# A change to a kernel

A Trainium2 kernel in Tile. Each change is traced through the code before it is run; then its result is given, and at the end why.

## The inputs

From the reference program:

~~~python
D_MODEL = 1024
BATCH = 1
SEQ = 1024
DEPTH = 1
DEC_BATCH = 8
DEC_SEQ = 4
PAST_LEN = 4096
PAGE_SIZE = 128
GDN_HEADS = 8
GDN_DK = 64
GDN_DV = 64
GDN_CONV = 4
GDN_CHUNK = 64
GDN_QK_DIM = GDN_HEADS * GDN_DK
GDN_V_DIM = GDN_HEADS * GDN_DV
GDN_CONV_DIM = 2 * GDN_QK_DIM + GDN_V_DIM
MLA_HEADS = 8
MLA_NOPE = 64
MLA_ROPE = 32
MLA_V = 64
MLA_KV_RANK = 128
MLA_Q_DIM = MLA_HEADS * (MLA_NOPE + MLA_ROPE)
ROPE_THETA = 10000.0
ATTN_Q_BLOCK = 128
MIX_WIDTH = GDN_V_DIM + MLA_HEADS * MLA_V
IN_SPLITS = (GDN_CONV_DIM, GDN_V_DIM, GDN_HEADS, GDN_HEADS, MLA_Q_DIM, MLA_KV_RANK, MLA_ROPE)
IN_DIM = sum(IN_SPLITS)
D_FF = 2816
N_MOD = 9
NORM_EPS = 1e-6
kernel_name = "hybrid_gdn_mla_macaron_adaln_step"
~~~

The reference program's inputs, by name, type and shape:

~~~text
x_prompt: float32 [1, 1024, 1024]
x_sample: float32 [8, 4, 1024]
cache_ckv: float32 [1, 320, 128, 128]
cache_krope: float32 [1, 320, 128, 32]
state_conv: float32 [1, 8, 3, 1536]
state_gdn: float32 [1, 8, 8, 64, 64]
page_table: int32 [8, 32]
c_prompt: float32 [1, 1024]
c_sample: float32 [8, 1024]
ada_w: float32 [1, 1024, 9216]
ada_b: float32 [1, 9216]
norm_ffn1: float32 [1, 1024]
ffn1_wi: float32 [1, 1024, 5632]
ffn1_wo: float32 [1, 2816, 1024]
norm_mix: float32 [1, 1024]
w_in: float32 [1, 1024, 2992]
gdn_conv_w: float32 [1, 4, 1536]
gdn_a_log: float32 [1, 8]
gdn_dt_bias: float32 [1, 8]
gdn_norm: float32 [1, 64]
mla_qn_norm: float32 [1, 64]
mla_qr_norm: float32 [1, 32]
mla_ckv_norm: float32 [1, 128]
mla_kr_norm: float32 [1, 32]
mla_kn_norm: float32 [1, 64]
mla_w_uk: float32 [1, 128, 8, 64]
mla_w_uv: float32 [1, 128, 8, 64]
w_out: float32 [1, 1024, 1024]
norm_ffn2: float32 [1, 1024]
ffn2_wi: float32 [1, 1024, 5632]
ffn2_wo: float32 [1, 2816, 1024]
~~~

## The kernel

This version passes the check below. Parts that the changes do not touch are left out, as marked.

~~~python
from contextlib import ExitStack
import numpy as np
import concourse.bass as bass
import concourse.tile as tile
from concourse import mybir
F32 = mybir.dt.float32
F32R = mybir.dt.float32r
I32 = mybir.dt.int32
AF = mybir.ActivationFunctionType
ALU = mybir.AluOpType
AX = mybir.AxisListType
PSUM = bass.MemoryType.PSUM
DRAM = bass.MemoryType.DRAM
P = 128
D = 1024
KT = D // P
NP = 1024
NSEQ = 8
NQ = 4
NS = NSEQ * NQ
NT = NP + NS
NB = 3
BW = NT // NB
NTL = 9
NMOD = 9
NROW = 1 + NSEQ
EPS = 1e-6
H = 8
PAST = 4096
CH = 2
ORDER = "k0 k1 m0 m1 m2 k2 k3 c0 I0 m3 m4 m5 F0 q0 q1 q2 q3 v0 v1 v2 v3 z0 z1 z2 z3"
PSQ = 3
# ... lines 33 to 38 stand in the diff
class Banks:
    def __init__(self, **pools):
        self.pools = pools
    def tile(self, shape, dtype, tag, name):
        return self.pools[tag].tile(shape, dtype, tag=tag, name=name)
class Kernel:
    def __init__(self, tc, ins, outs, dbg=None):
        self.tc, self.nc, self.i, self.o = tc, tc.nc, ins, outs
# ... lines 47 to 50 left out
    def pool(self, name, **kw):
        return self.ctx.enter_context(self.tc.tile_pool(reuse_waits="tile", name=name, **kw))
    def split(self, raw, shape, lo_eng=None):
# ... lines 54 to 56 left out
        nc.scalar.copy(hi, raw)
# ... lines 58 to 61 left out
    def load_cols(self, w, c0, n):
        raw = self.wraw.tile([P, KT, P], F32, tag="wraw", name="wraw")
        self.nc.sync.dma_start(out=raw[:, :, :n], in_=w[:, c0:c0 + n].rearrange("(k p) c -> p k c", p=P))
        return raw
    def load_rows(self, w, r0):
        raw = self.wraw.tile([P, D], F32, tag="wraw", name="wraw")
        self.nc.sync.dma_start(out=raw, in_=w[r0:r0 + P, :])
        return raw
    def mm3(self, out, whi, wlo, ahi, alo, first, last):
# ... lines 71 to 73 left out
        nc.tensor.matmul(out, wlo, ahi, start=False, stop=last)
# ... lines 75 to 86 left out
    def weights(self):
        e = ExitStack()
        self.wraw = e.enter_context(self.tc.tile_pool(reuse_waits="tile", name="wraw", bufs=3))
        self.wsp = e.enter_context(self.tc.tile_pool(reuse_waits="tile", name="wsp", bufs=1))
        return e
    def residents(self):
        e = ExitStack()
        xp = e.enter_context(self.tc.tile_pool(reuse_waits="tile", name="xp", bufs=1, side="right"))
# ... lines 95 to 97 left out
        return tp.tile(shape, F32, tag="r", name=name, bufs=self.rbufs)
    def segs(self, c0, n):
        out, at = [], c0
        while at < c0 + n:
            b = at // BW
            m = min((b + 1) * BW, c0 + n) - at
            out.append((b, at - b * BW, m, at - c0))
# ... lines 105 to 152 left out
    def ada(self, m0, nm, tp, ps, tag, bufs=0):
# ... lines 154 to 156 left out
        for j in range(2 * nm):
            c0 = m0 * D + j * 512
            for kp in range(4):
                raw = (tp.tile([P, 2, 512], F32, tag="adaw", name="adaw", bufs=bufs) if bufs
                       else self.wraw.tile([P, 2, 512], F32, tag="wraw", name="adaw"))
                nc.sync.dma_start(out=raw, in_=w[kp * 256:(kp + 1) * 256, c0:c0 + 512].rearrange("(k p) c -> p k c", p=P))
# ... lines 163 to 168 left out
        nc.scalar.copy(row[:np_], acc[:np_])
# ... lines 170 to 173 left out
        for j in range(2 * nm):
            m, k0 = m0 + j // 2, (j % 2) * 4
            nc.vector.tensor_tensor(out=self.modT[:, m, k0:k0 + 4, :], in0=pt[:, :, j, 0:NROW],
                                    in1=bias[:, m, k0:k0 + 4].unsqueeze(2).to_broadcast([P, 4, NROW]), op=ALU.add)
        for m in range(m0, m0 + nm):
# ... lines 179 to 188 left out
    def norm(self, mscale, mshift, tp, ps, between=None):
        nc = self.nc
        W = BW // 4
        ss = ps.tile([P, 512], F32, tag="C", name="ss")
# ... lines 193 to 211 left out
        for b in range(NB):
            x = self.xb[b]
            rb = ps.tile([P, 512], F32, tag="B" if b == 2 else "C", name="rb")
# ... lines 215 to 219 left out
            if n < BW:
# ... lines 221 to 226 left out
                nc.scalar.copy(hi[:, :, n:], t)
                nc.vector.tensor_tensor(out=lo[:, :, n:], in0=t, in1=f(hi[:, :, n:]), op=ALU.subtract)
            for k in range(KT):
# ... lines 230 to 233 left out
                if k in LOP:
                    nc.scalar.activation(t[:, :n], t[:, :n], AF.Identity, bias=sh)
                    nc.scalar.copy(hi[:, k, :n], t[:, :n])
# ... lines 237 to 241 left out
    def residual(self, b, d, m, ps, tp):
        nc = self.nc
        x = self.xb[b]
        n = BW if b < NB - 1 else BW - NS
        nc.vector.scalar_tensor_tensor(out=x[:, d, :n], in0=ps[:, :n], scalar=self.modT[:, m, d, 0:1], in1=x[:, d, :n],
                                       op0=ALU.mult, op1=ALU.add)
        if n < BW:
            t = tp.tile([P, NS], F32, tag="rt", name="rt", bufs=2)
# ... lines 250 to 256 stand in the diff
        def up(ff):
            gw = self.split(self.load_cols(wi, ff * P, P), (KT, P))
            uw = self.split(self.load_cols(wi, F + ff * P, P), (KT, P))
            res = []
            for b in range(NB):
                pg = ps.tile([P, 2, 512], F32, tag="A", name="pg")
                for g, (whi, wlo) in enumerate((gw, uw)):
                    for k in range(KT):
                        self.mm3(pg[:, g, :BW], whi[:, k, :], wlo[:, k, :], self.hhi[b][:, k, :], self.hlo[b][:, k, :], k == 0, k == KT - 1)
                    if g == 0:
                        hook(3.5)
                s = tp.tile([P, BW], F32, tag="fs", name="fs", bufs=2)
                nc.scalar.activation(s, pg[:, 0, :BW], AF.Silu)
                a = tp.tile([P, BW], F32, tag="fa", name="fa", bufs=2)
                nc.vector.tensor_tensor(out=a, in0=s, in1=pg[:, 1, :BW], op=ALU.mult)
                hl = tp.tile([P, 2, BW], F32R, tag="a", name="ahl", bufs=8)
                nc.scalar.copy(hl[:, 0], a)
                nc.vector.tensor_tensor(out=hl[:, 1], in0=a, in1=f(hl[:, 0]), op=ALU.subtract)
# ... lines 275 to 281 stand in the diff
                    po = ps.tile([P, 512], F32, tag="B", name="po")
                    for n, (ff, act) in enumerate(chunk):
                        self.mm3(po[:, :BW], ws[n][0][:, d * P:(d + 1) * P], ws[n][1][:, d * P:(d + 1) * P],
# ... lines 285 to 291 stand in the diff
        for c in chunks:
            cur = []
            for n, ff in enumerate(c):
                cur.append((ff, up(ff)))
# ... lines 296 to 305 stand in the diff
                for k in range(4):
                    nc.tensor.transpose(pt[:n, k, :], self.xb[b][:, 4 * g + k, cb:cb + n], self.ident)
                nc.vector.tensor_copy(yt[:n, 512 * g:512 * g + 512], pt[:n].rearrange("p a b -> p (a b)"))
            for r, m, p, t0 in parts:
                nc.sync.dma_start(out=self.rows_of(self.o["y_prompt"], self.o["y_sample"], p, t0, m), in_=yt[r:r + m])
    def key_tables(self, tp, ps, tag):
        nc, i = self.nc, self.i
# ... lines 313 to 331 left out
    def split_small(self, src, name, tmp, pool):
        nc = self.nc
        raw = tmp([P, 512], "sraw")
# ... lines 335 to 343 left out
    def proj_weights(self, eng=None):
# ... lines 345 to 347 left out
        m = sum(n for _, n in pieces)
        raw = self.wraw.tile([P, KT, P], F32, tag="wraw", name="wraw")
        at = 0
        for c0, n in pieces:
            nc.sync.dma_start(out=raw[:, :, at:at + n], in_=w[:, c0:c0 + n].rearrange("(k p) c -> p k c", p=P))
# ... lines 353 to 355 left out
        nc.scalar.copy(hi[:, :, :m], raw[:, :, :m])
        (eng or nc.gpsimd).tensor_tensor(out=lo[:, :, :m], in0=raw[:, :, :m], in1=f(hi[:, :, :m]), op=ALU.subtract)
        return hi, lo, m
    def proj(self, evac, ps, post=None):
        self.waiting.append((evac, post))
# ... lines 361 to 363 left out
        while self.worder and len(self.wready) < 3:
            self.wready.append(self.proj_weights())
        for b in range(NB):
            for (evac, post), (hi, lo, m) in zip(self.waiting, self.wready):
# ... lines 368 to 371 left out
                if b == NB - 1 and post is not None:
                    (self.active if n == 1 else self.held).append(post)
                if n == 1:
                    self.hook()
        del self.wready[:n]
        self.waiting = []
    def hook(self):
        done = object()
        for g in list(self.active):
            if next(g, done) is done:
                self.active.remove(g)
    def to_row(self, row):
        def evac(b, pp, m):
            self.nc.scalar.copy(row[:m, b * BW:(b + 1) * BW], pp[:m, :BW])
        return evac
    def to_tokens(self, row, m, ps, sink):
        nc = self.nc
        for t0, n, sz in ((0, 4, P), (4, 4, P), (8, 1, NS)):
            pt = ps.tile([P, 4, P], F32, tag="B", name="ptk")
            for t in range(n):
                c0 = (t0 + t) * P
                nc.tensor.transpose(pt[:sz, t, :m], row[:m, c0:c0 + sz], self.ident[:m, :m])
            sink(t0, n, sz, pt)
    def rsqrt(self, y, v, t):
        nc = self.nc
        nc.vector.tensor_scalar(y.bitcast(I32), v.bitcast(I32), -0.5, float(0x5f3759df), ALU.mult, ALU.add)
        for _ in range(3):
# ... lines 399 to 401 left out
    def pow_rs(self, out, ss, n, scale, tp, post=None, bufs=2):
# ... lines 403 to 412 left out
    def mixer_consts(self, mp, tp, ps):
# ... lines 414 to 418 left out
        self.convw = mp.tile([P, 4, 12], F32, name="convw")
        nc.vector.tensor_copy(self.convw, pt[:, 0, 0:48].rearrange("p (j m) -> p j m", m=12))
        st = tp.tile([24, 1536], F32, tag="stc", name="stc")
        nc.scalar.dma_start(out=st, in_=i["state_conv"][0].rearrange("s j c -> (s j) c"))
        self.stT = mp.tile([P, 12, 24], F32, name="stT")
        pt = ps.tile([P, 512], F32, tag="B", name="pt")
        for m in range(12):
# ... lines 426 to 431 stand in the diff
            setattr(self, nm, t)
        self.cpsel = mp.tile([P, 2, P], F32, name="cpsel")
        nc.vector.memset(self.cpsel, 0.0)
        for cp in range(2):
            nc.vector.memset(self.cpsel[cp * 64:cp * 64 + 64, cp, :], 1.0)
        self.g_q = mp.tile([P, 96], F32, name="g_q")
        for n, nm, d in ((0, "mla_qn_norm", 64), (64, "mla_qr_norm", 32)):
            nc.scalar.dma_start(out=self.g_q[:, n:n + d], in_=i[nm][0].rearrange("(o n) -> o n", o=1).to_broadcast([P, d]))
        self.g_ckv = self.bcast_load(mp, i["mla_ckv_norm"][0], P, "g_ckv")
        self.g_kr = self.bcast_load(mp, i["mla_kr_norm"][0], 32, "g_kr")
        self.g_kn = self.bcast_load(mp, i["mla_kn_norm"][0], 64, "g_kn")
        self.g_alog = self.bcast_load(mp, i["gdn_a_log"][0], H, "g_alog")
        self.g_dt = self.bcast_load(mp, i["gdn_dt_bias"][0], H, "g_dt")
    def gates(self, row, mp, tp, ps):
        nc = self.nc
        tb = mp.tile([P, NTL, 48], F32, name="tb")
# ... lines 448 to 453 left out
        sh = [P, NTL, H]
        new = lambda name: mp.tile(sh, F32, name=name)
# ... lines 456 to 478 left out
        al = mp.tile([P, H], F32, name="al")
# ... lines 480 to 488 left out
        self.gc = mp.tile([P, 8, H], F32, name="gc")
# ... lines 490 to 492 left out
        self.egc = mp.tile([P, 8, H], F32, name="egc")
# ... lines 494 to 496 left out
        self.ekd = mp.tile([P, 8, H], F32, name="ekd")
        nc.scalar.activation(self.ekd.rearrange("p t h -> p (t h)"), kd, AF.Exp)
        self.begc = mp.tile([P, 8, H], F32, name="begc")
        nc.vector.tensor_tensor(out=self.begc, in0=self.egc, in1=self.beta[:, 0:8, :], op=ALU.mult)
        self.eglS = mp.tile([P, 8, 2, 4], F32, name="eglS")
# ... lines 502 to 505 left out
        pb = ps.tile([P, 512], F32, tag="B", name="pb")
        bt = self.beta[:, 0:8, :].rearrange("p t h -> p (t h)")
        for cp in range(2):
            q = slice(cp * 64, cp * 64 + 64)
            nc.tensor.matmul(pb[q, 0:64], bt[q, :], self.ident[q, q], start=True, stop=True)
        nc.vector.tensor_copy(self.bi, pb[:, 0:64])
        nc.vector.tensor_copy(self.betaK, self.beta[:, 0:8, :])
        self.alpha = mp.tile([NS, H], F32, name="alpha")
# ... lines 514 to 516 left out
    def decay(self, m, mp, tp, ps):
# ... lines 518 to 542 left out
    def conv(self, m, tp, ps, post):
        nc = self.nc
        W = NP + 3 + 7 * NSEQ
        raw = self.r(tp, [P, W], "raw")
        sraw = raw[:, NP + 3:].rearrange("p (s r) -> p s r", r=7)
        def evac(b, pp, mm):
            n = BW if b < NB - 1 else BW - NS
            nc.scalar.copy(raw[:, 3 + b * BW:3 + b * BW + n], pp[:, :n])
            if n < BW:
                nc.scalar.copy(sraw[:, :, 3:7], pp[:, n:BW].rearrange("p (s q) -> p s q", q=NQ))
        self.proj(evac, ps, post(raw))
    def taps(self, m, raw, tp):
# ... lines 555 to 562 stand in the diff
        n = W - 3
        nc.scalar.activation(y[:, :n], raw[:, 0:n], AF.Copy, scale=self.convw[:, 0, m:m + 1])
        for j in range(1, 4):
            nc.vector.scalar_tensor_tensor(out=y[:, :n], in0=raw[:, j:j + n], scalar=self.convw[:, j, m:m + 1], in1=y[:, :n],
                                           op0=ALU.mult, op1=ALU.add)
        nc.scalar.activation(raw[:, :NP], y[:, :NP], AF.Silu)
        nc.scalar.activation(raw[:, NP:NT].rearrange("p (s q) -> p s q", q=NQ), y[:, NP + 3:W].rearrange("p (s r) -> p s r", r=7)[:, :, 0:4], AF.Silu)
        return raw, y
    def tok_l2(self, yt, post, tp, ps):
        nc = self.nc
        tok = self.r(tp, [P, NTL, 2, 64], "tok")
        ss = tp.tile([P, NTL * 2], F32, tag="tss", name="tss", bufs=2)
        nc.gpsimd.memset(ss[:, 16:18], 1.0)
        def sink(t0, n, sz, pt):
# ... lines 577 to 580 left out
            nc.scalar.copy(tok[:sz, t0:t0 + n].rearrange("p t r d -> p t (r d)"), pv)
        self.to_tokens(yt, P, ps, sink)
        rs = tp.tile([P, NTL * 2], F32, tag="trs", name="trs", bufs=2)
        self.pow_rs(rs, ss, NTL * 2, 1.0, tp, post)
# ... lines 585 to 594 left out
    def channels(self, tok, ps, out):
        nc = self.nc
        for g in range(2):
# ... lines 598 to 600 left out
            nc.scalar.copy(out[:, 512 * g:512 * (g + 1)], pt)
    def pair_products(self, lT, rT, dm, ps):
        nc = self.nc
        for r in range(2):
            pk = ps.tile([P, 8, 64], F32, tag="B", name="pk")
            q = slice(r * 64, r * 64 + 64)
            for t in range(8):
                for cp in range(2):
                    c0 = t * P + cp * 64
                    nc.tensor.matmul(pk[cp * 64:cp * 64 + 64, t, :], lT[q, c0:c0 + 64], rT[q, c0:c0 + 64], start=True, stop=True)
# ... lines 611 to 616 left out
    def dram(self):
        dp = self.pool("dram", bufs=1, space=DRAM)
# ... lines 619 to 622 left out
        self.qr_d = t("qr_d", [NTL, P, 768])
        self.v_d = t("v_d", [8, P, 512])
        self.a_d = t("a_d", [P, 8, H, 64])
        self.t_d = t("t_d", [P, 2, 32, 32])
        self.tn_d = t("tn_d", [P, 32, 32])
        self.smp_d = t("smp_d", [3, NQ, NSEQ, 512])
        self.smps_d = t("smps_d", [2, NQ, NSEQ, H])
        self.smpo_d = t("smpo_d", [NQ, NSEQ, 512])
        self.z_d = t("z_d", [4, P, NT])
# ... lines 632 to 646 stand in the diff
        dm = self.load_dm(m, tp)
        yield
        a = self.pair_products(kT, kT, dm, ps)
# ... lines 650 to 663 stand in the diff
        self.nc.sync.dma_start(out=kT, in_=self.kT_d[m])
        dm = self.load_dm(m, tp)
        yield
        self.channels(qd, ps, yt)
        self.nc.sync.dma_start(out=self.qd_d[m], in_=yt[:, :NP])
        yield
        self.to_dram(self.qk_d, m, self.pair_products(kT, qT, dm, ps))
    def load_dm(self, m, tp):
        dm = self.r(tp, [P, 8, 2, 64], "dml")
        self.nc.sync.dma_start(out=dm.rearrange("p t r i -> p (t r i)"), in_=self.dm_d[m])
        return dm
# ... lines 675 to 681 stand in the diff
                for r in range(2):
                    nc.vector.tensor_tensor(out=tok[:, t0:t0 + n, r, :], in0=pt[:, 0:n, r * 64:r * 64 + 64],
                                            in1=self.beta[:, t0:t0 + n, 2 * m + r].unsqueeze(2).to_broadcast([P, n, 64]), op=ALU.mult)
            else:
                nc.vector.tensor_copy(tok[:sz, 8].rearrange("p r d -> p (r d)"), pt[:sz, 0, :])
        self.to_tokens(yt, P, ps, sink)
        self.to_dram(self.vb_d, m, tok[:, 0:8])
        self.smp_out(2, m, tok)
    def invert(self, tp, rp):
        nc = self.nc
        M = tp.tile([P, 2, 32, 32], F32, name="M")
        low = self.r(rp, [P, 32, 32], "low")
        nc.sync.dma_start(out=low.rearrange("p a b -> p (a b)"), in_=self.i["k_low"].to_broadcast([P, 1024]))
        for b in range(2):
            for cp in range(2):
                r = cp * 64 + b * 32
                with nc.allow_non_contiguous_dma(reason="rows of 32 words"):
                    nc.sync.dma_start(out=M[cp * 64:cp * 64 + 64, b], in_=self.a_d[r:r + 32, :, :, b * 32:b * 32 + 32].rearrange("j t h i -> (t h) j i"))
        yield
        nc.gpsimd.tensor_tensor(out=M, in0=M, in1=self.bi.rearrange("p (b i) -> p b i", b=2).unsqueeze(2).to_broadcast([P, 2, 32, 32]), op=ALU.mult)
        yield
        yield
        for b in range(2):
            nc.gpsimd.memset(M[:, b].rearrange("p c i -> p (c i)")[:, 0::33], 1.0)
        for j in range(31):
            n, w = 31 - j, j + 1
            sh = [P, 2, n, w]
            t = tp.tile([P, 2 * n * w], F32, tag="inv", name="inv", bufs=1)
            tv = t.rearrange("p (b i c) -> p b i c", b=2, c=w)
            nc.vector.tensor_tensor(out=tv, in0=M[:, :, j, 0:w].unsqueeze(2).to_broadcast(sh), in1=M[:, :, j, j + 1:].unsqueeze(3).to_broadcast(sh), op=ALU.mult)
            nc.vector.tensor_tensor(out=M[:, :, j + 1:, 0:w], in0=M[:, :, j + 1:, 0:w], in1=tv, op=ALU.subtract)
            yield
        for b in range(2):
            X = self.r(rp, [P, 32, 32], "X")
            nc.gpsimd.tensor_tensor(out=X, in0=M[:, b].rearrange("p i c -> p c i"), in1=low.rearrange("p i c -> p c i"), op=ALU.mult)
            nc.sync.dma_start(out=self.t_d[:, b], in_=X)
            yield
        X = self.r(rp, [P, 32, 32], "X")
        nc.gpsimd.tensor_tensor(out=X, in0=M[:, 0], in1=low, op=ALU.mult)
        nc.sync.dma_start(out=self.tn_d, in_=X)
        yield
    def rope(self, r, n, out, tp, t0=0):
# ... lines 724 to 754 left out
        self.proj(self.to_row(row), ps, self.mla_q_post(m, row, tp, ps))
    def mla_q_post(self, m, row, tp, ps):
        nc = self.nc
        yield
        tok = self.r(tp, [P, NTL, P], "mqt")
        def sink(t0, n, sz, pt):
            nc.scalar.copy(tok[:sz, t0:t0 + n, :], pt[:sz, 0:n, :])
        self.to_tokens(row, P, ps, sink)
        nc.sync.dma_start(out=self.qr_d[0:8, :, m * P:(m + 1) * P].rearrange("t p c -> p t c"), in_=tok[:, 0:8])
        nc.sync.dma_start(out=self.qr_d[8, :NS, m * P:(m + 1) * P], in_=tok[:NS, 8])
    def mla_q_finish(self, t, rp, tp):
        nc = self.nc
        sz = P if t < 8 else NS
        q = self.r(rp, [P, 1, H, 96], "mq")
        if sz < P:
            nc.vector.memset(q, 0.0)
        qf = q.rearrange("p t h d -> p (t h d)")
        nc.sync.dma_start(out=qf[:sz], in_=self.qr_d[t, :sz])
        sq = self.r(rp, [P, H, 96], "mqs")
        nc.scalar.activation(sq, q[:, 0], AF.Square)
        ss = tp.tile([P, 3, 2, H], F32, tag="hs2", name="hs2", bufs=2)
        for n, (d0, d1) in enumerate(((0, 64), (64, 96))):
            nc.vector.tensor_reduce(out=ss[:, 0, n], in_=sq[:, :, d0:d1], axis=AX.X, op=ALU.add)
            nc.vector.tensor_scalar(ss[:, 0, n], ss[:, 0, n], 1.0 / (d1 - d0), EPS, ALU.mult, ALU.add)
        yield
        self.rsqrt(*(ss[:, n].rearrange("p a h -> p (a h)") for n in (1, 0, 2)))
        for n, (d0, d1) in enumerate(((0, 64), (64, 96))):
            nc.vector.tensor_tensor(out=q[:, 0, :, d0:d1], in0=q[:, 0, :, d0:d1], in1=ss[:, 1, n].unsqueeze(2).to_broadcast([P, H, d1 - d0]), op=ALU.mult)
        nc.gpsimd.tensor_tensor(out=q[:, 0], in0=q[:, 0], in1=self.g_q.unsqueeze(1).to_broadcast([P, H, 96]), op=ALU.mult)
        yield
        self.rope(q[:, :, :, 64:96], H, q[:, :, :, 64:96], tp, t)
        if sz == P:
            nc.sync.dma_start(out=self.qc_d[t], in_=qf)
        else:
            nc.gpsimd.tensor_copy(self.qs, q[:NS, 0])
        yield
    def mla_c(self, tp, mp, ps, rp):
        nc, o = self.nc, self.o
        row = self.r(rp, [P, NT], "ckr")
        self.proj(self.to_row(row), ps, self.mla_c_post(row, tp, mp, ps, rp))
    def mla_c_post(self, row, tp, mp, ps, rp):
        nc, o = self.nc, self.o
        yield
        c = self.r(rp, [P, NTL, 1, P], "ctok")
        nc.vector.memset(c[:, 8], 0.0)
        def sink(t0, n, sz, pt):
            nc.scalar.copy(c[:sz, t0:t0 + n, 0, :], pt[:sz, 0:n, :])
# ... lines 802 to 810 left out
        for t0, n, sz in ((0, 4, P), (4, 4, P), (8, 1, NS)):
# ... lines 812 to 815 left out
            nc.scalar.copy(self.cTh[:, t0 * P:t0 * P + w], pt[:, :w])
            nc.vector.tensor_tensor(out=self.cTl[:, t0 * P:t0 * P + w], in0=pt[:, :w], in1=f(self.cTh[:, t0 * P:t0 * P + w]), op=ALU.subtract)
            if t0 == 8:
                nc.scalar.copy(self.csT, pt[:, :NS])
# ... lines 820 to 822 left out
        self.kr = mp.tile([P, NTL, 1, 32], F32, name="kr")
# ... lines 824 to 828 left out
        for t in range(NTL):
# ... lines 830 to 841 left out
            if sz < P:
                nc.gpsimd.tensor_copy(self.rsn, rs[:NS])
                continue
# ... lines 845 to 847 left out
            nc.scalar.copy(v, pv)
# ... lines 849 to 852 left out
            nc.gpsimd.tensor_copy(kc[:, :, 64:96], self.kr[:, t, :, :].to_broadcast([P, H, 32]))
            nc.sync.dma_start(out=self.kc_d[t], in_=kc.rearrange("p h d -> p (h d)"))
    def proj_z(self, m, tp, ps):
        nc = self.nc
        zt = self.r(tp, [P, NT], "zt")
        self.proj(lambda b, pp, mm: nc.scalar.activation(zt[:, b * BW:(b + 1) * BW], pp[:, :BW], AF.Silu), ps)
        nc.sync.dma_start(out=self.z_d[m], in_=zt)
    def mixer_start(self):
        self.rbufs = 9
        self.wready, self.active, self.held = [], [], []
        self.waiting, self.together_n = [], 3
        first = {"k": 512, "q": 0, "v": 1024, "c": 2832, "m": 2064, "z": 1536}
        self.worder = [[(2048, 16), (2960, 32)]] + [[(first[t[0]] + int(t[1]) * P, P)] for t in ORDER.split() if t[0] in first]
        while len(self.wready) < 3:
            self.wready.append(self.proj_weights(WENG and self.nc.vector))
    def mixer_in(self):
        nc, tc = self.nc, self.tc
        order = ORDER.split()
        c = self.keep
        self.eglK = c.tile([P, 17, 4], F32, name="eglK")
        self.bi = c.tile([P, 64], F32, name="bi")
        self.betaK = c.tile([P, 8, H], F32, name="betaK")
        self.qs = c.tile([NS, H, 96], F32, name="qs")
        self.cs = c.tile([NS, P], F32, name="cs")
# ... lines 877 to 883 stand in the diff
                if t[0] == "k":
                    self.conv(4 + m, tp, ps, lambda raw: self.gdn_k(m, raw, tp, ps))
                elif t[0] == "q":
                    self.conv(m, tp, ps, lambda raw: self.gdn_q(m, raw, tp, ps))
                elif t[0] == "v":
                    self.conv(8 + m, tp, ps, lambda raw: self.gdn_v(m, raw, tp, ps))
                elif t[0] == "c":
                    self.mla_c(ml, mp, ps, tp)
                elif t[0] == "m":
                    self.mla_q(m, tp, ps)
                elif t[0] == "z":
                    self.proj_z(m, tp, ps)
                elif t[0] == "I":
                    self.active.append(self.invert(ml, tp))
                elif t[0] == "F":
                    self.active.append(self.in_turn([self.mla_q_finish(t, tp, ml) for t in range(NTL)]))
            with tc.tile_pool(reuse_waits="tile", name="tw0", bufs=1) as t0:
                row = self.r(tp, [P, NT], "bakr")
                self.proj(self.to_row(row), ps)
                start(order.pop(0), None)
                start(order.pop(0), None)
                self.mixer_consts(mp, t0, ps)
                self.active.append(self.in_turn([self.gates(row, mp, t0, ps)] + [self.decay(m, mp, tp, ps) for m in range(2)]))
                while order[0][0] == "m":
                    start(order.pop(0), None)
                while self.active:
                    self.hook()
            self.active = [self.in_turn([self.decay(m, mp, tp, ps) for m in range(2, 4)])] + self.held
            with tc.tile_pool(reuse_waits="tile", name="ml", bufs=1) as ml:
                self.wuv = self.split_small(self.i["mla_w_uv"][0].rearrange("r h d -> r (h d)"), "wuv", lambda s, nm: self.r(tp, s, nm), ml)
                for t in order:
# ... lines 915 to 918 left out
                        self.conv(m, tp, ps, lambda raw: self.gdn_q(m, raw, tp, ps))
                    elif t[0] == "v":
                        self.conv(8 + m, tp, ps, lambda raw: self.gdn_v(m, raw, tp, ps))
                    elif t[0] == "c":
                        self.mla_c(ml, mp, ps, tp)
                    elif t[0] == "m":
                        self.mla_q(m, tp, ps)
                    elif t[0] == "z":
                        self.proj_z(m, tp, ps)
                    elif t[0] == "I":
                        self.active.append(self.invert(ml, tp))
                    elif t[0] == "S":
                        self.active.append(self.gdn_sample(tp))
                    elif t[0] == "F":
                        self.active.append(self.in_turn([self.mla_q_finish(t, tp, ml) for t in range(NTL)]))
                nc.vector.tensor_copy(self.eglK[0:64, 0:16, :], self.eglS[0:64].rearrange("p t c q -> p (t c) q"))
                nc.vector.tensor_copy(self.eglK[64:P, 1:17, :], self.eglS[64:P].rearrange("p t c q -> p (t c) q"))
                while self.active:
                    self.hook()
                for g in range(3):
                    pt = ps.tile([P, 4, P], F32, tag="B", name="pnc")
                    for m in range(4):
                        nc.tensor.transpose(pt[:27, m, :], self.ncv[:, 4 * g + m, :], self.ident)
                    nv = self.r(tp, [27, 512], "ncvo")
                    nc.vector.tensor_copy(nv, pt[:27].rearrange("p m c -> p (m c)"))
# ... lines 944 to 949 stand in the diff
    def mix_tiles(self):
        self.mix = [self.hp.tile([P, KT, BW], F32, tag=f"hi{b}", name=f"mix{b}") for b in range(NB)]
    def mix_at(self, k, rows, c0, n):
        return [(self.mix[b][rows, k, cb:cb + m], off, m) for b, cb, m, off in self.segs(c0, n)]
    def mix_split(self, b, tp):
        nc = self.nc
        m = self.mix[b]
# ... lines 957 to 961 left out
        for k in range(0, KT, 2):
            nc.scalar.copy(hi[:, k:k + 2], m[:, k:k + 2])
            nc.vector.tensor_tensor(out=lo[:, k:k + 2], in0=m[:, k:k + 2], in1=f(hi[:, k:k + 2]), op=ALU.subtract)
        return hi, lo
    def gdn_out(self, o, sz, c0, tp, ps, tag):
# ... lines 967 to 981 left out
        nc.sync.dma_start(out=zt[:, :, :sz], in_=self.z_d[:, :, c0:c0 + sz].rearrange("m p c -> p m c"))
        for v, off, n in self.mix_at(slice(0, 4), slice(0, P), c0, sz):
            nc.vector.scalar_tensor_tensor(out=v, in0=pt[:, :, off:off + n], scalar=self.g_gdn, in1=zt[:, :, off:off + n], op0=ALU.mult, op1=ALU.mult)
    def scan_gen(self, tp, ps, tag):
        nc = self.nc
        S = tp.tile([P, 4, 64], F32, tag="S", name="S0", bufs=2)
# ... lines 988 to 990 left out
        def prep(T):
# ... lines 992 to 995 left out
            us = tp.tile([P, H, 32], F32, tag="sU", name="sU", bufs=1)
# ... lines 997 to 1006 left out
            for cp in range(2):
# ... lines 1008 to 1011 left out
                nc.vector.scalar_tensor_tensor(out=us[r1], in0=pU[r1], scalar=-1.0, in1=self.betaK[r1, T, :].unsqueeze(2).to_broadcast([32, H, 32]), op0=ALU.mult, op1=ALU.mult)
                for h in range(H):
                    nc.tensor.matmul(pV[r0, h, :], us[r1, h, :], tt[r1, h, 32:64], start=True, stop=True)
                nc.scalar.copy(tt[r0, :, 32:64], pV[r0])
# ... lines 1016 to 1021 left out
            for cp in range(2):
# ... lines 1023 to 1025 left out
                nc.scalar.copy(d["w"][:, cp], pw)
# ... lines 1027 to 1030 left out
            for cp in range(2):
                for hp in range(2):
# ... lines 1033 to 1035 left out
                    nc.scalar.copy(st[s][half(cp)], pu[half(cp)].rearrange("p (q r) d -> p q r d", r=2)[:, :, hp, :])
# ... lines 1037 to 1039 left out
        for s in range(17):
# ... lines 1041 to 1053 left out
            last = S
            S = tp.tile([P, 4, 64], F32, tag="S", name="S", bufs=2)
            srows = allp or half(act[0][0])
            if not allp:
                other = half(1 - act[0][0])
                nc.vector.tensor_copy(S[other], last[other])
            nc.vector.tensor_tensor(out=S[srows], in0=last[srows], in1=self.eglK[srows, s, :].unsqueeze(2).to_broadcast([srows.stop - srows.start, 4, 64]), op=ALU.mult)
# ... lines 1061 to 1068 left out
            for hp, n in act:
                d, cp = ds[n // 2], n % 2
                for q in range(4):
                    nc.tensor.matmul(po[half(cp), q, :], d["qd"][half(hp), q, cp * 64:cp * 64 + 64], last[half(hp), q, :], start=True, stop=True)
            for hp, n in act:
                nc.scalar.copy(ds[n // 2]["o"][half(n % 2), :, hp, :], po[half(n % 2)])
# ... lines 1075 to 1090 left out
    def gdn_sample(self, tp, ps, tag):
# ... lines 1092 to 1110 left out
        def sums(out):
            n = 32
            while n > 1:
# ... lines 1114 to 1118 left out
        for t in range(NQ):
# ... lines 1120 to 1125 left out
            yield from sums(vp)
# ... lines 1127 to 1135 left out
            yield from sums(o[:, t, :])
# ... lines 1137 to 1144 left out
    def mla_prompt_gen(self, tp, ps):
# ... lines 1146 to 1156 left out
        for r in range(2):
            for g in range(2):
                cs = slice(512 * g, 512 * g + 512)
                nc.scalar.copy(qk[r]["khi"][96:104, cs], one[96:104])
                nc.scalar.copy(qk[r]["klo"][96:104, cs], zero[96:104])
# ... lines 1162 to 1164 left out
        def prep(h):
# ... lines 1166 to 1174 left out
            for n in ("q", "k"):
                hi, lo = T[n + "hi"], T[n + "lo"]
                for g in range(2):
# ... lines 1178 to 1181 left out
                    nc.scalar.copy(hi[:96, cs], pt[:96])
# ... lines 1183 to 1185 left out
            for qi in range(8):
                qc = slice(qi * P, qi * P + P)
                for c in range(0, qi + 1, 4):
# ... lines 1189 to 1196 left out
                    if qi == 5 and c == 0:
                        nc.scalar.copy(vhi[:, :, o], v)
# ... lines 1199 to 1203 left out
            for g in range(2):
# ... lines 1205 to 1208 left out
                nc.scalar.copy(T["qhi"][96:104, cs], t[96:104])
                nc.vector.tensor_tensor(out=T["qlo"][96:104, cs], in0=t[96:104], in1=f(T["qhi"][96:104, cs]), op=ALU.subtract)
            yield
        late, done, pas = [], [], {}
        def pv(h, qc, k, off, hi, lo):
            vhi, vlo = va[h % 2]
            if k == 0:
                pas[h, qc] = ps.tile([P, 512], F32, tag="V", name="pa")
            last = k == ORDER[qc][-1]
            self.mm3(pas[h, qc][:, off:], vhi[:, k], vlo[:, k], hi[:, off:], lo[:, off:], k == 0, last)
            if last:
                raw = tp.tile([P, 512], F32, tag="rc", name="rc", bufs=2)
                nc.scalar.copy(raw, pas.pop((h, qc)))
                done.append([2, h, qc, raw])
        def finish(h, qc, raw):
# ... lines 1224 to 1229 left out
            pb = ps.tile([P, 512], F32, tag="B", name="pb")
            for t in range(4):
                nc.tensor.matmul(pb[rows, t * P:t * P + P], rl[:, t:t + 1].to_broadcast([P, 64]), self.ident, start=True, stop=True)
            for v, o, n in self.mix_at(4 + h // 2, rows, qc * 512, 512):
                nc.vector.tensor_tensor(out=v, in0=pb[rows, o:o + n], in1=raw[rows, o:o + n], op=ALU.mult)
        def behind(lag):
            if len(late) > lag:
                pv(*late.pop(0))
            for d in list(done):
                d[0] -= 1
                if d[0] < 0:
                    finish(*d[1:])
                    done.remove(d)
        ORDER = ((0, 3, 2, 1), (0, 7, 6, 5, 1, 2, 3, 4))
        def products(h):
            T = qk[h % 2]
            for qc in range(2):
                for k in ORDER[qc]:
# ... lines 1248 to 1258 left out
                    nc.scalar.copy(hi[:, off:], pf[:, off:])
                    nc.gpsimd.tensor_tensor(out=lo[:, off:], in0=pf[:, off:], in1=f(hi[:, off:]), op=ALU.subtract)
                    late.append((h, qc, k, off, hi, lo))
                    behind(2)
                    yield
        for _ in prep(0):
            yield
        for h in range(H):
            nxt = prep(h + 1) if h + 1 < H else iter(())
            for _ in products(h):
                for _ in range(2):
                    next(nxt, None)
                yield
            for _ in nxt:
                yield
        while late or done:
            behind(0)
            yield
    def sample_gen(self, tp, ps):
# ... lines 1278 to 1280 left out
        B = lambda shape, name: ps.tile(shape, F32, tag="B", name=name)
# ... lines 1282 to 1288 left out
        def fetch():
# ... lines 1290 to 1292 left out
            if c % 2 == 0:
                krs.append(T([P, 16, 32], "krh", tag="krh", bufs=3))
            pieces.append(T([P, 8 * P], "ck", tag="ck", bufs=NBUF))
# ... lines 1296 to 1310 left out
        for g in range(2):
            pt = B([P, 512], "pwk")
            for h in range(4):
                c0 = (4 * g + h) * 64
                nc.tensor.transpose(pt[:64, h * P:(h + 1) * P], wuk[:, c0:c0 + 64], self.ident)
            nc.vector.tensor_copy(wukT[:, 4 * g:4 * g + 4, :], pt[:64].rearrange("p (h r) -> p h r", h=4))
            yield
        pa = B([P, H, NSEQ, NQ], "pqa")
        for h in range(H):
            nc.tensor.matmul(pa[:, h].rearrange("p s q -> p (s q)"), wukT[:, h, :], qsT[0:64, h, :], start=True, stop=True)
        qah, qal = (tp.tile([P, NSEQ, H, NQ], F32R, name=n) for n in ("qah", "qal"))
        qabs = T([P, NSEQ, H, NQ], "qabs", tag="sc", bufs=1)
        nc.vector.tensor_copy(qabs, pa.rearrange("p h s q -> p s h q"))
# ... lines 1324 to 1366 left out
        for _ in range(NBUF):
# ... lines 1368 to 1371 left out
        def half(s, g, pS, ss):
# ... lines 1373 to 1377 left out
            nc.scalar.copy(rx.rearrange("p j (a q) -> p (j a) q", q=NQ), rs.unsqueeze(2).to_broadcast([P, P, NQ]))
# ... lines 1379 to 1383 left out
            nc.scalar.copy(kT, pK)
# ... lines 1385 to 1391 left out
            nc.scalar.copy(sc, pR)
# ... lines 1393 to 1398 left out
            if g == 1:
                yield from soft(s)
        def soft(s):
# ... lines 1402 to 1410 left out
            for g in range(2):
# ... lines 1412 to 1414 left out
                nc.scalar.copy(pr[:, g].rearrange("p j m a -> p (j m a)"), pt)
# ... lines 1416 to 1424 left out
            for _ in range(4):
# ... lines 1426 to 1431 left out
        prev = None
        for n in range(8 * NSEQ + 1):
            cur = None
            if n < 8 * NSEQ:
                while len(pieces) <= n // 4 * 2 + 1:
# ... lines 1437 to 1444 left out
                nc.scalar.copy(hi, pt)
# ... lines 1446 to 1449 left out
            if prev is not None:
                pn, phi, plo = prev
# ... lines 1452 to 1468 left out
                if m == 3:
                    beside.append(half(s, g, pS, ss))
            prev = cur
        while beside:
# ... lines 1473 to 1525 left out
    def together(self, gens, filler):
        gens = [[0.0, *g] for g in gens]
        fill = [0.0, *filler]
        while gens:
            for g in [fill] + gens:
                g[0] += g[2]
                while g[0] >= 1:
# ... lines 1533 to 1536 left out
    def mixer_heads(self):
        nc, tc, i = self.nc, self.tc, self.i
        self.mix_tiles()
        with tc.tile_pool(reuse_waits="tile", name="mc", bufs=1) as mc:
# ... lines 1541 to 1554 left out
            with tc.tile_pool(reuse_waits="tile", name="sq", bufs=1, side="right") as sq, tc.tile_pool(reuse_waits="tile", name="psq", bufs=PSQ, space=PSUM) as pq:
                smp = self.sample_gen(sq, pq)
                with tc.tile_pool(reuse_waits="tile", name="mpp", bufs=1) as mp, tc.tile_pool(reuse_waits="tile", name="psm", bufs=1, space=PSUM) as ps:
                    with tc.manual_schedule(engines={mybir.EngineType.Pool}):
                        self.together([(self.mla_prompt_gen(mp, ps), 1)], (smp, RATIO[0]))
                with tc.tile_pool(reuse_waits="tile", name="sc", bufs=1) as sp, tc.tile_pool(reuse_waits="tile", name="pss", bufs=7 - PSQ, space=PSUM) as ps:
                    with tc.manual_schedule(engines={mybir.EngineType.Pool}):
                        self.together([(self.scan_gen(sp, ps, "S"), 1), (self.gdn_sample(sp, ps, "S"), RATIO[2])], (smp, RATIO[1]))
                    for _ in smp:
                        pass
    def mixer_out(self, tp, ps, after):
        wo = self.i["w_out"][0]
# ... lines 1567 to 1572 left out
        load = lambda d: self.split(self.load_cols(wo, d * P, P), (KT, P))
# ... lines 1574 to 1581 left out
        after()
def _consts():
# ... lines 1584 to 1595 left out
    d["k_rope"] = e(np.concatenate([np.cos(ang), np.sin(ang)], 1).reshape(NTL, P, 32).transpose(1, 0, 2))
    return d
def body(tc, ins, outs):
    k = Kernel(tc, ins, outs)
    nc = tc.nc
    with k.ctx:
        k.setup()
        k.dram()
        def run(gen):
            for _ in gen:
                pass
        with k.weights():
            with k.residents():
                with tc.tile_pool(reuse_waits="tile", name="ps1", bufs=2, space=PSUM) as ps, \
                        tc.tile_pool(reuse_waits="tile", name="tn", bufs=1, side="right") as tn:
                    with tc.tile_pool(reuse_waits="tile", name="t0", bufs=1) as tp:
                        def modulation():
                            k.key_tables(tp, ps, "C")
                            run(k.ada(0, 2, tp, ps, "C", 7))
                        k.load_x(ps, "C")
                        k.small_vectors(tp, ps, "C")
                        k.norm(1, 0, tn, ps, modulation)
                    with tc.tile_pool(reuse_waits="tile", name="t1", bufs=1) as tp, tc.tile_pool(reuse_waits="tile", name="tk", bufs=1) as tk:
                        def background():
                            yield from k.ada(2, 1, tk, ps, "C")
                            for m in (3, 5, 7):
                                yield from k.ada(m, 2, tk, ps, "C")
                        bg, credit = background(), [0.0]
                        def hook(us):
                            credit[0] += us
                            while credit[0] > 0:
                                next(bg, None)
                                credit[0] -= 1.85
                        def after():
                            run(bg)
# ... lines 1631 to 1637 stand in the diff
        k.mixer_heads()
        with k.weights(), k.residents():
            for b in range(NB):
# ... lines 1641 to 1647 stand in the diff
        "norm_ffn2", "ffn2_wi", "ffn2_wo"]
_OUTS = {"y_prompt": (1, NP, D), "y_sample": (NSEQ, NQ, D), "new_ckv_prompt": (1, 1, NP, P), "new_krope_prompt": (1, 1, NP, 32),
         "new_conv_prompt": (1, 1, 3, 1536), "new_gdn_prompt": (1, 1, H, 64, 64), "new_ckv_sample": (1, NSEQ, NQ, P),
         "new_krope_sample": (1, NSEQ, NQ, 32), "new_conv_sample": (1, NSEQ, 3, 1536), "new_gdn_sample": (1, NSEQ, H, 64, 64)}
def kernel(**inputs):
    import concourse.bacc as bacc
    from concourse.bass_utils import run_bass_kernel_spmd
    nc = bacc.Bacc("TRN2", target_bir_lowering=False, num_devices=1)
    arrays, ins, outs = {}, {}, {}
    given = {n: np.ascontiguousarray(inputs[n]) for n in _INS}
    given.update(_consts())
    for n, a in given.items():
        arrays[n] = a
        ins[n] = nc.dram_tensor(n, a.shape, mybir.dt.from_np(a.dtype), kind="ExternalInput").ap()
    for n, shape in _OUTS.items():
        outs[n] = nc.dram_tensor(n, shape, F32, kind="ExternalOutput").ap()
    with tile.TileContext(nc) as tc:
        body(tc, ins, outs)
    r = run_bass_kernel_spmd(nc, [arrays], core_ids=[0])
    return tuple(r.results[0][n] for n in _OUTS)
~~~

## The check

Each version is built for the chip and then run in the instruction-level simulator with its race detector on. The run must end, and the outputs must be finite and agree with the reference within bounds. A version can fail by a data race, a semaphore race, a deadlock, NaN or inf, wrong values, a read of memory that it has not written, or a refusal by the build. The simulator fills memory that was never written with NaN and refuses most reads of bytes that still belong to an earlier tile. Tile gives a tile its slot at its first write; tiles of one tag take their slots in the order in which the code first writes them, while other ready work may be reordered; a deadlock over slots is found when the kernel is built.

## Change 1, to the kernel above

~~~diff
--- before.py
+++ after.py
@@ -33,6 +33,7 @@
 ADDP = 2
 WENG = 0
 LOP = (1, 3, 5, 7)
+LAG = (2, 1, 1)
 RATIO = (1.2, 6.0, 1.2)
 def f(ap):
     return ap.bitcast(F32)
@@ -250,7 +251,7 @@
             nc.vector.tensor_tensor(out=t.rearrange("p (s q) -> p s q", q=NQ), in0=ps[:, n:BW].rearrange("p (s q) -> p s q", q=NQ),
                                     in1=self.modT[:, m, d, 1:].unsqueeze(2).to_broadcast([P, NSEQ, NQ]), op=ALU.mult)
             nc.vector.tensor_tensor(out=x[:, d, n:], in0=x[:, d, n:], in1=t, op=ALU.add)
-    def ffn(self, wi, wo, mgate, tp, ps, after, hook=lambda us: None):
+    def ffn(self, wi, wo, mgate, tp, ps, hook=lambda us: None, after=None, each=None):
         nc = self.nc
         nf = wo.shape[0] // P
         F = wo.shape[0]
@@ -275,7 +276,7 @@
                 res.append(hl)
                 hook(3.5)
             return res
-        def down(chunk, after=None):
+        def down(chunk, last=False):
             ws = [self.split(self.load_rows(wo, ff * P), (D,)) for ff, _ in chunk]
             for b in range(NB):
                 for d in range(KT):
@@ -285,7 +286,9 @@
                                  act[b][:, 0], act[b][:, 1], n == 0, n == len(chunk) - 1)
                     self.residual(b, d, mgate, po, tp)
                     hook(0.45 * len(chunk))
-            if after:
+                if last and each:
+                    each(b)
+            if last and after:
                 after()
         chunks = [list(range(c, min(c + CH, nf))) for c in range(0, nf, CH)]
         prev = None
@@ -296,10 +299,12 @@
                 if n == 0 and prev is not None:
                     down(prev)
             prev = cur
-        down(prev, after)
-    def store_y(self, tp, ps, tag):
+        down(prev, True)
+    def store_y(self, ps, tag, block):
         nc = self.nc
         for b, cb, n, parts in self.tok_tiles():
+            if b != block:
+                continue
             yt = self.wraw.tile([P, D], F32, tag="wraw", name="yt")
             for g in range(2):
                 pt = ps.tile([P, 4, P], F32, tag=tag, name="pt")
@@ -426,6 +431,8 @@
             nc.tensor.transpose(pt[:, m * 24:(m + 1) * 24], st[:, m * P:(m + 1) * P], self.ident[:24, :24])
         nc.vector.tensor_copy(self.stT, pt[:, 0:288].rearrange("p (m r) -> p m r", r=24))
         self.ncv = mp.tile([P, 12, 27], F32, name="ncv")
+        self.zero3 = mp.tile([P, 3], F32, name="zero3")
+        nc.vector.memset(self.zero3, 0.0)
         for nm, shape in (("k_lcum", [P, P]), ("k_ball", [P, P]), ("k_lm", [P, 64]), ("k_rope", [P, NTL, 32])):
             t = mp.tile(shape, F32, name=nm)
             nc.scalar.dma_start(out=t, in_=i[nm])
@@ -555,8 +562,8 @@
         nc = self.nc
         W = NP + 3 + 7 * NSEQ
         sraw = raw[:, NP + 3:].rearrange("p (s r) -> p s r", r=7)
-        nc.gpsimd.memset(raw[:, 0:3], 0.0)
-        nc.gpsimd.tensor_copy(sraw[:, :, 0:3], self.stT[:, m, :].rearrange("p (s j) -> p s j", j=3))
+        nc.scalar.copy(raw[:, 0:3], self.zero3)
+        nc.scalar.copy(sraw[:, :, 0:3], self.stT[:, m, :].rearrange("p (s j) -> p s j", j=3))
         nc.gpsimd.tensor_copy(self.ncv[:, m, 0:3], raw[:, NP:NP + 3])
         nc.gpsimd.tensor_copy(self.ncv[:, m, 3:27].rearrange("p (s j) -> p s j", j=3), sraw[:, :, 4:7])
         y = self.r(tp, [P, NTL * P], "cy")
@@ -632,15 +639,15 @@
         self.qc_d, self.kc_d = (t(n, [8, P, 768]) for n in ("qc_d", "kc_d"))
     def gdn_k(self, m, raw, tp, ps):
         yt, y = self.taps(4 + m, raw, tp)
-        yield
+        yield from self.wait(LAG[0])
         l2 = self.tok_l2(yt, None, tp, ps)
         tok = next(l2)
-        yield
+        yield from self.wait(LAG[1])
         next(l2, None)
         self.to_dram(self.kbe_d, m, self.scaled(tok, self.begc, m, y))
         self.to_dram(self.kd_d, m, self.scaled(tok, self.ekd, m, yt))
         self.smp_out(1, m, tok)
-        yield
+        yield from self.wait(LAG[2])
         kT = self.r(tp, [P, NP], "kT")
         self.channels(tok, ps, kT)
         self.nc.sync.dma_start(out=self.kT_d[m], in_=kT)
@@ -650,14 +657,14 @@
         self.nc.sync.dma_start(out=self.a_d[:, :, 2 * m:2 * m + 2, :], in_=a)
     def gdn_q(self, m, raw, tp, ps):
         yt, y = self.taps(m, raw, tp)
-        yield
+        yield from self.wait(LAG[0])
         l2 = self.tok_l2(yt, 64 ** -0.5, tp, ps)
         tok = next(l2)
-        yield
+        yield from self.wait(LAG[1])
         next(l2, None)
         self.smp_out(0, m, tok)
         qd = self.scaled(tok, self.egc, m, y)
-        yield
+        yield from self.wait(LAG[2])
         qT = self.r(tp, [P, NP], "qT")
         self.channels(tok, ps, qT)
         kT = self.r(tp, [P, NP], "kT")
@@ -675,7 +682,7 @@
     def gdn_v(self, m, raw, tp, ps):
         nc = self.nc
         yt, y = self.taps(8 + m, raw, tp)
-        yield
+        yield from self.wait(LAG[0])
         tok = y.rearrange("p (t r d) -> p t r d", r=2, d=64)
         def sink(t0, n, sz, pt):
             if t0 < 8:
@@ -877,7 +884,7 @@
         self.krs = c.tile([NS, 32], F32, name="krs")
         self.csT = c.tile([P, NS], F32, name="csT")
         self.rsn = c.tile([NS, H], F32, name="rsn")
-        with tc.tile_pool(reuse_waits="tile", name="pswb", bufs=4, space=PSUM) as pb, tc.tile_pool(reuse_waits="tile", name="pswa", bufs=4, space=PSUM) as pa, tc.tile_pool(reuse_waits="tile", name="mw", bufs=1) as mp, tc.tile_pool(reuse_waits="tile", name="tw", bufs=1) as tp:
+        with tc.tile_pool(reuse_waits="tile", name="pswa", bufs=4, space=PSUM) as pa, tc.tile_pool(reuse_waits="tile", name="pswb", bufs=4, space=PSUM) as pb, tc.tile_pool(reuse_waits="tile", name="mw", bufs=1) as mp, tc.tile_pool(reuse_waits="tile", name="tw", bufs=1) as tp:
             ps = Banks(A=pa, B=pb)
             def start(t, ml):
                 m = int(t[1])
@@ -944,6 +951,9 @@
                     cs = slice(512 * g, 512 * g + 512)
                     nc.sync.dma_start(out=self.o["new_conv_prompt"][0, 0][:, cs], in_=nv[0:3])
                     nc.sync.dma_start(out=self.o["new_conv_sample"][0].rearrange("s j c -> (s j) c")[:, cs], in_=nv[3:27])
+    def wait(self, n):
+        for _ in range(n):
+            yield
     def in_turn(self, gens):
         for g in gens:
             yield from g
@@ -1631,7 +1641,7 @@
                             k.norm(4, 3, tn, ps, k.mixer_start)
                             for b in range(NB):
                                 nc.sync.dma_start(out=k.x_d[b], in_=k.xb[b].rearrange("p k t -> p (k t)"))
-                        k.ffn(ins["ffn1_wi"][0], ins["ffn1_wo"][0], 2, tp, ps, after, hook)
+                        k.ffn(ins["ffn1_wi"][0], ins["ffn1_wo"][0], 2, tp, ps, hook, after)
             k.keep = k.ctx.enter_context(tc.tile_pool(reuse_waits="tile", name="keep", bufs=1, side="right"))
             with tc.manual_schedule(engines={mybir.EngineType.Pool}):
                 k.mixer_in()
@@ -1641,7 +1651,7 @@
                 nc.sync.dma_start(out=k.xb[b].rearrange("p k t -> p (k t)"), in_=k.x_d[b])
             with tc.tile_pool(reuse_waits="tile", name="ps2", bufs=2, space=PSUM) as ps, tc.tile_pool(reuse_waits="tile", name="t2", bufs=1) as tp:
                 k.mixer_out(tp, ps, lambda: k.norm(7, 6, tp, ps))
-                k.ffn(ins["ffn2_wi"][0], ins["ffn2_wo"][0], 8, tp, ps, lambda: k.store_y(tp, ps, "C"))
+                k.ffn(ins["ffn2_wi"][0], ins["ffn2_wo"][0], 8, tp, ps, each=lambda b: k.store_y(ps, "C", b))
 _INS = ["x_prompt", "x_sample", "cache_ckv", "cache_krope", "state_conv", "state_gdn", "page_table", "c_prompt", "c_sample",
         "ada_w", "ada_b", "norm_ffn1", "ffn1_wi", "ffn1_wo", "norm_mix", "w_in", "gdn_conv_w", "gdn_a_log", "gdn_dt_bias", "gdn_norm",
         "mla_qn_norm", "mla_qr_norm", "mla_ckv_norm", "mla_kr_norm", "mla_kn_norm", "mla_w_uk", "mla_w_uv", "w_out",
~~~

### Trace

1. The hunks, in order.
- `LAG = (2, 1, 1)` is a new constant.
- `ffn` gets the parameter order `hook, after, each`. `down(chunk, last)` calls `each(b)` per block.
- `store_y(ps, tag, block)` filters `tok_tiles()`. It touches tag "wraw" (3 slots), PSUM tag "C" and `xb[b]`.
- `mixer_consts` adds `zero3`, [P, 3], in `mp`, with a Vector memset.
- `taps` turns two Pool writes of `raw` into `nc.scalar.copy`.
- `gdn_k`, `gdn_q` and `gdn_v` replace some yields by `self.wait(LAG[..])`.
- Pools `pswa` and `pswb` change places.
- A new `wait` generator is added, and the two `k.ffn` calls are adapted.

2. Do arguments bind properly? The first call passes `..., tp, ps, hook, after`, which matches `hook, after`, with `each` None. The second passes `each=` only, so `hook` is the default lambda and `after` is None. `store_y(ps, "C", b)` matches `(self, ps, tag, block)`. `if last and after` guards None. `down(prev)` in the loop leaves `last` False. Nothing is misbound.

3. Is `xb[b]` final when `each(b)` stores it? `nf` = 2816/128 = 22 and CH = 2, so there are 11 chunks. The last is (20, 21), run by `down(prev, True)`. For b = 0, d runs 0..7, each `residual` updates `x[:, d]`, then `each(0)` is traced. For b = 1 and b = 2 it is the same. `store_y` reads `self.xb[b][:, 4*g+k, cb:cb+n]`, only columns of block b, so no token tile reaches a block still awaiting its residual. Each tile belongs to exactly one b, and b = 0, 1, 2 are all visited, so all of the output is written if `tok_tiles` is re-callable; it is called as a fresh method each time.

4. Can `yt` in "wraw" jam? In the last `down`, `ws` comes from `split(load_rows)`. The raw tiles' readers are the split's copy and subtract, traced before block 0. So the three slots free without needing any `yt`. PSUM in "ps2" holds tags A (2 banks × 2), B (2) and C (2) = 8 banks. Tag C was already used there by `store_y`. The space does not change.

5. Who writes `zero3` before the first `taps`? `k0` and `k1` are started before `mixer_consts`, but `conv` only builds the generator through `post(raw)`. The first three projections go together (`together_n = 3`), so their posts land in `self.held`, and `self.active` takes `self.held` only after `mixer_consts`. A post starts at the first `next`, after the memset has been traced. `mp` ("mw") stays open through the whole loop. This closes with `self.active = [...] + self.held`. `stT` and `convw` have the same lifetime.

6. Are the two Scalar copies legal and ordered? Shapes: [P, 3] to [P, 3], and [P, 8, 3] from `stT[:, m, :]` rearranged to (8, 3). All are F32 in SBUF, which ScalarE reads and writes. W = 1024+3+56 = 1083, and sraw begins at 1027. The evacuation writes 3..1026 and rows 3:7 of each 7, so rows 0:3 and columns 0..2 are filled by the copies. The Pool `tensor_copy` into `ncv` reads `raw[:, 1024:1027]` and rows 4:7, written by the evacuation. The taps read `raw[:, j:j+n]` after the copies. Tile derives those cross-engine dependencies. Pool is in manual order, and removing two instructions from it leaves no wait behind, as Tile generates all of them.

7. Does the longer lag exceed the nine "r" slots? Hooks come three per single projection. Call h0 the hook at which a post first runs. The old q timing was taps h0, tok h1, scaled h2, qT/kT/dm h3, channels h4, pair h5. The new one is h0, h2, h3, h4, h5, h6. At h4 the next q ran its taps at h3, and the one after had its b = 0 evacuation before h4. Live in code order when q0 requests `dm`: yt, y, qT, kT, dm, raw1, cy1, raw2, plus `low` from `invert` and `mq` from `mla_q_finish`. That makes 10. The old schedule gives yt, y, qT, kT, dm, raw1, low = 7. This looks like a deadlock and needs following.

8. Must `dm` wait for something behind itself? The next step, `self.channels(qd, ps, yt)` followed by the DMA of `yt`, requires no "r" tile. It reads y, writes the already placed yt through a "B" bank and Scalar, and no earlier unissued "B" tile depends on `dm`. Other ready work may be reordered past the blocked load, so y and yt are released and `dm` gets a slot. Before it, `mq` and `mqs` see raw0, y0, tok0, raw1, cy1, raw2, low, mq, mqs = 9, and `qT` sees 9 as `mqs` is dead. They fit. Step 7's ten is therefore a stall, not a cycle.

9. Next place: h5 to h6. At h5 the order is channels(q0), then tok1: qT, kT, dm, raw1, cy1, raw2, tok1, low, mq = 9. At h6 `pair_products(kT, qT, dm, ps)` has its result lines left out. If it made a separate tile there would be nine live, as mq is dead by then in code order; the old timing at h5 has the same set and mq besides, so the lag adds no tile there.

10. The held pair: k0 and k1 run in the same hooks. At hook 3 they allocate tok0 and tok1, then k2's taps allocate cy2: raw0, cy0, tok0, raw1, cy1, tok1, raw2, cy2 = 8. Before hook 4, raw3's first write makes 9. `decay` runs at the head of the list, and its lines are left out. A tenth tile of its own would wait for `scaled`, which frees cy0 and raw0 and takes no "r" tile. Only if `decay` issued a Pool instruction on a blocked tile ahead of a Pool instruction in `scaled` would the manual order close a cycle. The printed lines do not show that. This stays a residual risk.

11. `gdn_v` with wait 2: it holds raw and y one hook longer, allocates no tok, and qT/kT/dm of q3 drain meanwhile. The peak does not lie above that of the q phase.

12. Pool swap: 4 + 4 banks either way, and both tags are found through `Banks(A=pa, B=pb)`. The banks trade users, and the reuse against the earlier "ps1" pool is tracked by Tile. Nothing refers to bank numbers.

13. Is `wait` drained correctly? `yield from self.wait(1)` equals one yield; `wait(2)` equals two. `while self.active: self.hook()` runs until all generators end, so the added yield loses no work. `wait` does not collide with the attribute `waiting`.

14. Weighing. Values are unchanged, the new operands are legal, and the order is tracked. The riskiest new access is the Scalar read of `zero3`, closed by the posts being held until after `mixer_consts`. The remaining danger is a slot cycle in tag "r" around the held k pair with `decay`, possible only through unseen lines. The forecast is a pass, with deadlock as the alternative.

Verdict before the run: it passes the check (chance of passing: 80 in 100).

### Result

The version produced NaN or inf.

~~~text
NonfiniteError: a_d_80 has 16384 nan elements, 25%
~~~

## Trying a fix

The message counts 16384 NaN, 25%, so the access covers 65536 elements: the size of one `invert` read, 32 rows x 8 x `H` x 32. A quarter of it is two heads, one `m` of `gdn_k`. With one projection per `proj`, as the left-out lines likely give here, k3's post first runs at its third hook, h0, and c0 supplies h1 to h3. I0 then appends `invert`, whose reads are traced at h4, after k3's step. Formerly k3 stored `a_d` at h4; `LAG[0] = 2` moves that store to h5, so the read precedes it in program order and no dependency orders them. A repair can start `invert` later by the added lag. A wait tied to `LAG` inside `invert` keeps `LAG` and covers both starts.

~~~diff
--- before.py
+++ after.py
@@ -697,4 +697,5 @@
     def invert(self, tp, rp):
         nc = self.nc
+        yield from self.wait(sum(LAG) - 3)
         M = tp.tile([P, 2, 32, 32], F32, name="M")
         low = self.r(rp, [P, 32, 32], "low")
~~~

`sum(LAG) - 3` is 1, so `invert` reads at h5, after k3 has stored in the same hook because k3 stands earlier in `active`. Tile then orders the reads behind the store. The tile `low` again follows k3's products, as before the change. The later `X` tiles move by one hook, which could shift pressure on the nine "r" slots, but `invert` still finishes, before the final drain. `kT_d` has far more distance. A pass is likely. Chance of passing: 87 in 100.

The patched version passed the check.

The pass confirms that starting `invert` one hook later removes the NaN; that k3 is the missing quarter rests on hook counts through left-out lines of `proj`, as the try says. The patched version was not run on a chip. One phrase of the try is too wide: "no dependency orders them" is true only of the order that the values need, since Tile does hold the later-traced store behind the read. The patch cures the fault and keeps `LAG`. It still relies on a count: `sum(LAG) - 3` fits this `ORDER`, and nothing checks that all four stores have been traced.

## Why change 1 failed

Tile tracks dependencies in traced order, so it could only order k3's later-traced store behind the read. Before the change, list order and yield counts alone protected these lines: k3's last step fell in the very hook in which `invert` first ran, and k3 stood ahead of it in `active`, with no hook to spare. A chip would be harmed: it would invert whatever bytes DRAM held for the last head pair.

The trace in hindsight. Step 13 is the miss. It said "the added yield loses no work" and checked that every generator ends, not what another generator reads in between. No step paired `out=self.a_d[:, :, 2 * m:2 * m + 2, :]` in `gdn_k` with `in_=self.a_d[r:r + 32, :, :, b * 32:b * 32 + 32]` in `invert`.

Step 7 had the tools: three hooks per projection, a table of old and new hooks for q, and `low` of `invert` counted among the slots. The same table for k, with "k3 c0 I0 m3" from `ORDER`, would have shown the fault. Step 10 followed the k generators too, but only for slots. The slot search in steps 7 to 10 named a possible deadlock; neither run reported one. Step 14's "the order is tracked" took Tile's tracking for a guarantee that the producer is traced before the consumer. Its "Values are unchanged" is false, because `M` took in bytes that had not been written, and so is its claim that the remaining danger is a slot cycle.

To carry over. When a change adds, removes or moves yields in generators that are advanced in turn, recount, for each buffer that one generator writes and another reads, in DRAM or on chip, the hook of the write and the hook of the first read; within one hook, the order of the list decides. Tile orders accesses as traced and cannot put a later-traced write before an earlier-traced read.
